# A change to a kernel

A Trainium2 kernel in raw Bass. Each change is traced through the code before it is run; then its result is given, and at the end why.

## The inputs

From the reference program:

~~~python
D_MODEL = 1024
BATCH = 1
SEQ = 256
DEPTH = 2
N_META = 16
GRID_W = 64
BLOCK = 128
FRONT_PAD = BLOCK - N_META
EPS = 1e-6
D_FF = 4 * D_MODEL
A_HEADS = 4
A_DK = 128
A_DV = 128
A_CHUNK = 64
A_CONV = 5
A_QKW = A_HEADS * A_DK
A_VW = A_HEADS * A_DV
B_HEADS = 8
B_KV = 2
B_HD = 64
B_WIN = 128
B_QW = B_HEADS * B_HD
B_KVW = B_KV * B_HD
C_HEADS = 8
C_KV = 2
C_HD = 128
C_QW = C_HEADS * C_HD
C_KVW = C_KV * C_HD
ROPE_THETA = 10000.0
MIX_AB = A_VW + B_QW
AB_SIZES = (A_QKW, A_QKW, A_VW, A_VW, 2 * A_HEADS, 2 * A_HEADS, B_QW, B_KVW, B_KVW)
IN_AB = sum(AB_SIZES)
IN_C = C_QW + 2 * C_KVW
N_MEM = 256
NEG_INF = -1e30
HEAD_DIM = 64
ROPE_DIM = HEAD_DIM // 4
ROPE_THETA_2 = 500000.0
A_HEADS_2 = 8
A_WIDTH = A_HEADS_2 * HEAD_DIM
MOBA_BLOCK = 256
MOBA_TOPK = 3
MOBA_QCHUNK = 32
B_GROUPS = 8
B_WIDTH = B_GROUPS * HEAD_DIM
GMLP_CHUNK = 128
GLA_HEADS = 4
GLA_DK = (D_MODEL // 2) // GLA_HEADS
GLA_DV = D_MODEL // GLA_HEADS
GLA_LOWRANK = 16
GLA_TAU = 16.0
GLA_CHUNK = 64
def setup_inputs(seed=0):
    out = dict(first_inputs(seed))
    for name, value in second_inputs(seed + 1).items():
        if name != "x":
            out[name + "_2"] = value
    return out
def setup_inputs(seed=0):
    import zlib
    import numpy as np
    out = dict(_drawn_inputs(seed))
    spreads = {}
    factors = {'attn_norm_g': 3.498,
     'a_out_norm_g': 5.881,
     'b_q_norm_g': 8.0,
     'b_k_norm_g': 8.0,
     'b_sink': 8.0,
     'c_q_norm_g': 8.0,
     'c_k_norm_g': 8.0,
     'norm_mix_2': 3.08,
     'norm_mem_q_2': 8.0,
     'norm_mem_kv_2': 8.0,
     'norm_ffn_2': 3.991,
     'ev_q_gain_2': 8.0,
     'ev_k_gain_2': 8.0,
     'ev_b_s_2': 8.0,
     'ev_ln_g_2': 8.0,
     'ev_ln_b_2': 8.0,
     'od_b_g_2': 8.0,
     'od_o_gain_2': 7.978,
     'xa_q_gain_2': 8.0,
     'xa_k_gain_2': 8.0}
    for name, (base, spread) in spreads.items():
        noise = np.random.default_rng([zlib.crc32(name.encode()), seed]).standard_normal(out[name].shape)
        drawn = base * np.exp(spread * noise) if base else spread * noise
        out[name] = jnp.asarray(drawn.astype(out[name].dtype))
    for name, factor in factors.items():
        out[name] = (out[name] * factor).astype(out[name].dtype)
    return out
~~~

## The kernel

This version passes the check below. Parts that the changes do not touch are left out, as marked.

~~~python
from contextlib import ExitStack
import numpy as np
import concourse.bass as bass
from concourse import mybir
F32, F32R, I32 = mybir.dt.float32, mybir.dt.float32r, mybir.dt.int32
ALU, ACT, AX = mybir.AluOpType, mybir.ActivationFunctionType, mybir.AxisListType
P = 128
D = 1024
KD = D // P
NMETA, SEQ, GRID_W = 16, 256, 64
T = NMETA + SEQ
REAL = slice(NMETA, T)
# ... lines 13 to 151 left out
def program(nc, w, out):
# ... lines 153 to 155 left out
    with ExitStack() as ctx:
# ... lines 157 to 176 left out
        work = sb("work", [P, 2656])
        att = sb("att", [P, 2128])
        mx = sb("mx", [P, 14304])
# ... lines 180 to 184 left out
        def area(tensor, at, *shape):
            n = int(np.prod(shape))
            ap = tensor[:, at:at + n]
            if len(shape) == 2:
                ap = ap.rearrange("p (a b) -> p a b", a=shape[0])
            if len(shape) == 3:
                ap = ap.rearrange("p (a b c) -> p a b c", a=shape[0], b=shape[1])
            return ap
# ... lines 193 to 206 left out
        ff_z, ff_s, ff_a = area(work, 0, 2, T), area(work, 544, 2, T), area(work, 1088, 2, T)
        hn_sq, hn_r, hn_n, hn_t = area(work, 0, 2, 512), area(work, 1024, 2, T), area(work, 1568, 2, T), area(work, 2112, 2, T)
# ... lines 209 to 214 left out
        x_rows, meta_rows = area(mx, 0, 2, D), area(mx, 2 * D, D)
        gain_rows, late_rows = area(mx, 3 * D, P), area(mx, 3 * D + P, P)
        mem_rows = area(mx, 8192, 2, D)
        PAD = T + 4
        xa = area(mx, 0, 12, PAD)
        v_tok, k_tok = area(mx, 0, 3, 4, P), area(mx, 1536, 3, 4, P)
        za = area(mx, 3312, 4, T)
        qb, kb, kdup, vb = area(mx, 4400, 4, T), area(mx, 5488, T), area(mx, 5760, 2, T), area(mx, 6304, 3, P)
        qkv = area(mx, 6688, 12, T)
        o_delta = qkv[:, 8:12]
        inner = area(mx, 9952, 2176 + 2176)
        qe_f, qe_b = area(mx, 5488, 1152), area(att, 0, 1152)
        state = area(mx, 4400, 2, 4, P)
# ... lines 228 to 230 left out
        dm = {chain: area(work, BLOCK * r, BLOCK) for r, chain in enumerate(CHAINS)}
# ... lines 232 to 241 left out
        kdec = {(0, 0): area(a_lo_f32, 0, BLOCK), (2, 1): area(a_lo_f32, BLOCK, BLOCK),
                (1, 0): area(work, 4 * BLOCK, BLOCK), (1, 1): area(squares[:].rearrange("p a t -> p (a t)"), 0, BLOCK)}
# ... lines 244 to 248 left out
        head_sq, head_cos, head_sin = area(att, 0, 2, SEQ), area(mx, 3584, 2, SEQ), area(mx, 4096, 2, SEQ)
        turn_cos, turn_sin = area(mx, 0, 2, SEQ), area(mx, 512, 2, SEQ)
        pair_p, pair_pt = area(att, 0, 4, SEQ), area(att, 1024, 8, P)
        pair_m, pair_nm, pair_den, pair_inv = (area(small, 720 + 4 * i, 2, 2) for i in range(4))
        pair_sq = area(work, 1568, 2, 2 * SEQ)
# ... lines 254 to 261 left out
        qc, kc, vc = area(mx, 0, 8, SEQ), area(mx, 2048, 2, T), area(mx, 2592, 3, SEQ)
        xk, xv, xq = area(mx, 0, 8, SEQ), area(mx, 2048, 2, D), area(mx, 4096, 8, SEQ)
        mq, mk, mv = area(mx, 4096, 4, SEQ), area(mx, 5120, 4, SEQ), area(mx, 6144, 2, BLOCK)
        gu, gv, gt = area(mx, 7168, 4, SEQ), area(mx, 8192, 2, BLOCK), area(mx, 9216, 2, BLOCK)
        ws_rows, ws_t = gt, area(mx, 10240, 8, P)
        ln_g, ln_b, b_s = area(mx, 11264, BLOCK), area(mx, 11776, BLOCK), area(mx, 12288, 4, P)
        cos_m, sin_m = area(mx, 12800, SEQ), area(mx, 13056, SEQ)
        angle = area(att, 0, 4, SEQ)
        pos_i = area(mx, 13312, SEQ)
        lq, lk, lv, lr = area(mx, 4096, 4, SEQ), area(mx, 5120, 4, SEQ), area(mx, 6144, 2, D), area(mx, 8192, 8, SEQ)
        la, lo_t = area(mx, 10240, 4, SEQ), area(mx, 11264, 8, SEQ)
        wg1, wg2 = area(small, 300, KD, 16), area(mx, 13312, BLOCK)
        scan_keep = area(mx, 13824, SEQ)
# ... lines 275 to 277 left out
        q_ext, l_tmp, ks_t = area(work, 0, 4, 5 * 64), area(work, 1536, 4, SEQ), lo_t[:, 0:4]
        g_mu, g_var, l_dec = area(small, 16, 16), area(small, 32, 16), area(small, 48, 4, 4)
        out_rows = area(mx, 0, 2, D)
        x_in, ident_in, cst_in, gains_in, rows_in, misc_in, late_in, mem_in, ws_in, wg_in = (
            sem(n) for n in "x_in ident_in cst_in gains_in rows_in misc_in late_in mem_in ws_in wg_in".split())
        raw_in = [sem("raw_in0"), sem("raw_in1")]
        high_split, low_split = sem("high_split"), sem("low_split")
        tile_summed, tile_read = sem("tile_summed"), sem("tile_read")
        turned, turn_read = sem("turned"), sem("turn_read")
        operand_high, operand_split = sem("operand_high"), sem("operand_split")
        squared, sum_added = sem("squared"), sem("sum_added")
        norm_summed, norm_ln, rs_ready = sem("norm_summed"), sem("norm_ln"), sem("rs_ready")
        rs_turned, rs_tok_ready = sem("rs_turned"), sem("rs_tok_ready")
        ff_ready, silu_ready = sem("ff_ready"), sem("silu_ready")
        hn_squared, hn_summed, hn_ln, hn_rs, hn_scaled = (
            sem(n) for n in "hn_squared hn_summed hn_ln hn_rs hn_scaled".split())
        hn_swapped, hn_roped, hn_gated = sem("hn_swapped"), sem("hn_roped"), sem("hn_gated")
        at_scored, at_biased, at_max, at_exp, at_prob = (
            sem(n) for n in "at_scored at_biased at_max at_exp at_prob".split())
        at_turned, at_copied, at_summed = sem("at_turned"), sem("at_copied"), sem("at_summed")
        query_squared, query_summed, query_scaled = sem("query_squared"), sem("query_summed"), sem("query_scaled")
        pair_scored, pair_max, pair_exp, pair_prob = sem("pair_scored"), sem("pair_max"), sem("pair_exp"), sem("pair_prob")
        pair_turned, pair_copied, pair_summed = sem("pair_turned"), sem("pair_copied"), sem("pair_summed")
# ... lines 301 to 307 stand in the diff
            "l_q l_qc l_qx l_off l_offc l_low l_lowc l_w_high l_w_low l_o l_oc l_qk l_scan rope_angle rope_sin silu_done silu_r ws_read "
            "ws_turned ").split()}
        landed_at, tile_at, wide, quarter_done, so_far = [], [0], [], [], [0, 0]
        for ph in phases.values():
            for i, loads in enumerate(ph.blocks):
                so_far[len(landed_at) % 2] += 16 * len(loads)
                landed_at.append(so_far[len(landed_at) % 2])
                wide.append(loads[0][0] is None)
                done = ph.done or ((2, 4, 6, 8) if wide[-1] else (2, 2, 4, 4) if i in ph.token_blocks else (1, 2, 3, 4))
                quarter_done.append([tile_at[-1] + n for n in done])
                tile_at.append(tile_at[-1] + (8 if wide[-1] else 4))
        LOOP_BLOCKS, LOOP_TILES, LOOP_LANDED, LOOP_UNITS = 4, 24, 32, 2
        def looped(count, per_iteration, g):
            return count if g is None else per_iteration * g + count
        def raw_quarter(b, q):
            slot = raw[:, b % 2]
            if wide[b]:
                slot = slot.rearrange("p (k two) n -> p k (two n)", two=2)
            n = (2 if wide[b] else 1) * P
            return slot[:, :, q * n:(q + 1) * n]
        def quarter(part, b, q):
            return part[:, q].rearrange("p (k n) -> p k n", n=(2 if wide[b] else 1) * P)
        def attention_out(operand, x):
# ... lines 331 to 339 left out
            return gt[:, c].rearrange("p (g i) -> p g i", g=4)
        EV_PAIRS = [(m, j) for m in range(2) for j in range(4)]
        queries_scaled = (5, 7)
        def od_fill(i):
            return 4 + 3 * i, 7 + 3 * i
        WINDOW_PAIRS, GATE_TILE = 8, 12
        WINDOW_UNITS = WINDOW_PAIRS + 1
        def pair_of(k):
            return k // 4 + 1, k % 4
        def pair_heads(i):
            return slice(64 * i, 64 * i + 64)
        def head_keys(i):
            return slice(1 + T * i, 1 + T * i + T)
        def head_blocks(i):
            first = 1 if i == 0 else SINK_KEYS + NMETA
            return [slice(first + c * P, first + (c + 1) * P) for c in range(2)]
        META_BLOCK = slice(SINK_KEYS - NMETA, SINK_KEYS + NMETA)
        def qkvz_bank(n):
            return tile_bank[n % 3]
        conv_part, conv_pair, conv_four = area(mx, 9952, 2, T), area(mx, 9952 + 2 * T, 2, T), area(mx, 9952 + 4 * T, 2, 4, T)
        def delta_sums(h):
            return tile_bank[h][:, 0:T] if h < 3 else b5[:, 0:T]
        def given_taps(c):
# ... lines 363 to 372 stand in the diff
        EARLY_PARTS = 4
        def part_bank(t):
            return b6 if t < EARLY_PARTS else tile_bank[t % 4]
        KEY_DECAYS, QUERY_DECAYS = ((0, 0), (2, 1), (1, 0), (1, 1)), ((0, 1), (1, 0), (1, 1), (2, 0))
        KEY_NORMS = ((1, 0), (1, 1), (2, 0), (0, 1))
        VALUES = ((0, 0), (2, 1), (1, 0), (1, 1), (2, 0), (0, 1))
        TOP = 6
        def prepared(chain):
            return PREPARED.index(chain) + 1
        def made(chain):
            return CHAINS.index(chain) + 1
        def products_order(chain):
            return FIRST.index(chain) + 1 if chain in FIRST else CHAINS.index(chain) + 3
        def chain_at(level, chain):
            return 4 * (level - 1) + CHAINS.index(chain) + 1
        def tokens_of(chain):
            s, e = TILES[chain[0]]
            return s, e, e - s
        def heads_of(n):
            return [slice(h * n, (h + 1) * n) for h in range(A_HEADS)]
        def first_bank(d, what):
            at_ = 64 * (3 * d + what % 3)
            return b7[:, at_:at_ + 64]
# ... lines 396 to 434 left out
        def delta_turns():
            for source in (8, 4):
                for m in range(3):
                    yield m, source
# ... lines 439 to 444 left out
        def _(sp):
# ... lines 446 to 448 left out
            def rows(target, at, n, source):
                sp.dma_start(target[at:at + n], source).then_inc(rows_in, 16)
# ... lines 451 to 462 left out
            def load(b, loads, g=None):
                if b >= 2:
                    sp.wait_ge(low_split, looped(4 * (b - 1), 4 * LOOP_BLOCKS, g))
                for into, width, source in loads:
                    chunks = source.shape[1]
# ... lines 468 to 472 left out
                    sp.dma_start(target, source).then_inc(raw_in[b % 2], 16)
# ... lines 474 to 490 left out
        def _(pe):
# ... lines 492 to 559 left out
            def norm_turn(source, starts, bank=b6):
# ... lines 561 to 563 left out
                for i, s in enumerate(starts):
                    mm = pe.transpose(bank[:, i * P:(i + 1) * P], source[:, s:s + P], ident)
# ... lines 566 to 739 left out
            def delta_keys(chain):
                s, e, n = tokens_of(chain)
                for h, hs in enumerate(heads_of(n)):
                    mm = pe.matmul(key_bank(chain)[0:n, hs], qkv[:, 4 + h, s:e], qkv[:, 4 + h, s:e], start=True, stop=True)
                mm.then_inc(M["d_gk"], 1)
            def delta_queries(chain):
                s, e, n = tokens_of(chain)
                pe.wait_ge(M["d_diff"], prepared(chain))
                pe.wait_ge(M["d_egr"], prepared(chain))
                for h, hs in enumerate(heads_of(n)):
                    mm = pe.matmul(query_bank(chain)[0:n, hs], qkv[:, 4 + h, s:e], qkv[:, h, s:e], start=True, stop=True)
                mm.then_inc(M["d_kq"], 1)
            def delta_first(chain):
# ... lines 753 to 757 left out
                for h, hs in enumerate(heads_of(n)):
                    pe.matmul(key_bank(chain)[0:n, hs], qkv[:, 4 + h, s:e], qkv[:, 4 + h, s:e], start=True, stop=True)
                for h, hs in enumerate(heads_of(n)):
                    mm = pe.matmul(query_bank(chain)[0:n, hs], qkv[:, 4 + h, s:e], qkv[:, h, s:e], start=True, stop=True)
# ... lines 762 to 861 left out
            def state_update(chain):
                n = tokens_of(chain)[2]
                pe.wait_ge(M["d_kdec"], KEY_DECAYS.index(chain) + 1)
# ... lines 865 to 894 left out
            def gated_delta():
                pe.wait_ge(M["d_copied"], 6)
# ... lines 897 to 1039 left out
            def turn_rows(banks, jobs):
# ... lines 1041 to 1043 left out
                for lo, rows, source in jobs:
                    mm = pe.transpose(banks[n % len(banks)][:, lo:lo + rows], source, ident[0:rows, 0:rows])
# ... lines 1046 to 1050 left out
            for k in range(KD):
# ... lines 1052 to 1054 left out
                for lo, rows, source in ((0, NMETA, meta_rows[0:NMETA, ks]), (NMETA, P, x_rows[:, 0, ks]), (NMETA + P, P, x_rows[:, 1, ks])):
                    mm = pe.transpose(chunk_bank(k)[:, lo:lo + rows], source, ident[0:rows, 0:rows])
# ... lines 1057 to 1089 left out
            mm.then_inc(M["ab_turned"], 1)
# ... lines 1091 to 1130 left out
                                           start=False, stop=c == 1)
                else:
                    for g, odd in ((0, 0), (0, 1), (1, 0), (1, 1)):
                        for c, (s, e) in enumerate(TILES):
                            by_head = win_pt[0:e - s, c].rearrange("p (h q) -> p h q", q=NMETA)
                            mm = pe.matmul(b7[pair_heads(odd), 32 * g:32 * g + 32].rearrange("p (h q) -> p h q", q=NMETA),
                                           vb[0:e - s, c, pair_heads(g)], by_head[:, 4 * g + odd:4 * g + 4:2], start=c == 0,
                                           stop=c == 2)
                mm.then_inc(at_summed, 1)
            def delta_sum(which):
                if which == KEYS:
                    pe.wait_ge(tile_read, tile_at[first_of("ab_out")])
                    pe.wait_ge(at_biased, WINDOW_PAIRS)
                else:
                    pe.wait_ge(M["d_ln"], 1)
                pe.wait_ge(M["d_sq"], which + 1)
                for h in range(A_HEADS):
                    mm = pe.matmul(delta_sums(h), ones, delta_sq[which][:, h], start=True, stop=True)
                mm.then_inc(M["d_qsum"], 1)
            turn_list = list(delta_turns())
            def delta_turn(i, m, source):
                s, e = TILES[m]
                if source == 4:
# ... lines 1154 to 1159 stand in the diff
                    mm = pe.transpose(tile_bank[i % 4][0:e - s, h * P:(h + 1) * P], qkv[:, source + h, s:e], ident)
                mm.then_inc(M["d_turned"], 1)
            def delta_decays():
                pe.wait_ge(M["d_gates"], 1)
                for c, (s, e) in enumerate(TILES):
                    n = e - s
                    for d in range(2):
                        mm = pe.matmul(tile_bank[3][0:n, 8 * c + 4 * d:8 * c + 4 * d + 4], table(("tri_f", "tri_b")[d])[0:n, 0:n],
                                       decay[0:n, c, 4 * d:4 * d + 4], start=True, stop=True)
                mm.then_inc(M["d_cum"], 1)
            for k in range(WINDOW_UNITS + 1):
                if k < WINDOW_UNITS and k != 7:
                    window_scores(k)
                if k < 7:
                    qkvz_tile(2 * k + 2)
                if k == 0:
                    pe.wait_ge(M["ab_turn_read"], 1)
                if k == 1:
                    pe.wait_ge(at_copied, 1)
                    delta_decays()
                if k == 8:
                    delta_sum(KEYS)
                if k >= 1:
# ... lines 1183 to 1185 left out
                if k == 1:
                    pe.wait_ge(M["d_cum_read"], 1)
# ... lines 1188 to 1192 left out
                if k == 8:
                    delta_sum(QUERIES)
            for i, (m, source) in enumerate(turn_list):
                delta_turn(i, m, source)
# ... lines 1197 to 1428 left out
        def _(act):
# ... lines 1430 to 1435 left out
            def split_high(b, q, g=None):
# ... lines 1437 to 1442 left out
                act.activation(quarter(w_hi, b, q), raw_quarter(b, q), ACT.Copy).then_inc(high_split, 1)
# ... lines 1444 to 1451 left out
            def finish_chunk(k, norm, ready, ts, source=None):
                f = fin[0]
                fin[0] += 1
                x = hidden[:, k, ts] if source is None else source
                act.wait_ge(*ready)
                act.activation(normed[0][:, k, ts], x, ACT.Copy, scale=gain(norm, k)).then_inc(operand_high, 1)
# ... lines 1458 to 1460 left out
                act.activation(squares[:, f % 2, ts], x, ACT.Square).then_inc(squared, 1)
# ... lines 1462 to 1469 left out
            def norm_steps(units, used=lambda v, i: (hn_scaled, v - 1), banks=(b4, b5)):
                base = hn[0]
                def square(i):
                    source, columns, _, tokens, wait = units[i]
# ... lines 1474 to 1477 left out
                    act.activation(hn_sq[:, v % 2, 0:columns], source, ACT.Square).then_inc(hn_squared, 1)
# ... lines 1479 to 1507 left out
            def query_square(target, source, wait):
# ... lines 1509 to 1512 left out
                act.activation(target, source, ACT.Square).then_inc(query_squared, 1)
            def query_scale(target, source, mean, count):
                act.wait_ge(query_summed, count)
                link(act.activation(target, source, ACT.Ln, bias=eps, scale=mean))
                act.activation(target, target, ACT.Exp, scale=-0.5).then_inc(query_scaled, 1)
            def attention(units, between=None):
# ... lines 1519 to 1531 left out
                def copy(i):
# ... lines 1533 to 1538 left out
                    while c < len(rows):
# ... lines 1540 to 1542 left out
                        ins = act.activation(at_pt[0:rows[c], v % 2, c:e, 0:x["nq"]],
                                             turn_bank(x, v)[0:rows[c], c * P:e * P].rearrange("p (c q) -> p c q", q=P)[:, :, 0:x["nq"]],
                                             ACT.Copy)
                        c = e
                    ins.then_inc(at_copied, 1)
                def result(i):
                    x, v = units[i], base + i
                    act.wait_ge(at_summed, v + 1)
                    act.activation(attention_out(product[0], x), attention_bank(x, v), ACT.Copy).then_inc(operand_high, 1)
# ... lines 1552 to 1572 left out
            def pair_copy(v):
# ... lines 1574 to 1577 left out
                act.activation(pair_pt[:, v % 2 * 4:v % 2 * 4 + n], b6[:, 0:n * P].rearrange("p (c q) -> p c q", q=P), ACT.Copy)\
                    .then_inc(pair_copied, 1)
            def pair_result(v):
                m, j = EV_PAIRS[v]
                act.wait_ge(pair_summed, v + 1)
                act.activation(product[0][:, j, 16 + m * P:16 + (m + 1) * P], b7[:, 0:P], ACT.Copy).then_inc(operand_high, 1)
# ... lines 1584 to 1589 left out
            def mlp_relu(name, norm, ts):
                first, base, f0 = phases[name].first, op[0], ff[0]
                def up(b, unit, g=None):
                    for t in range(4):
                        act.wait_ge(ff_ready, looped(f0 + 4 * unit + t + 1, 4 * LOOP_UNITS, g))
                        act.activation(product[0][:, 4 * (unit % 2) + t, ts], ff_a[:, t % 2, ts], ACT.Copy).then_inc(operand_high, 1)
# ... lines 1596 to 1617 left out
            def mlp_swiglu(name, norm, ts):
                b, n = phases[name].first, ts.stop - ts.start
                for i in range(D_FF2 // HALF):
                    for t in range(4):
                        if t < 2:
                            act.wait_ge(tile_read, tile_at[b] + t + 1)
                            act.activation(ff_s[:, t, 0:n], ff_z[:, t, 0:n], ACT.Silu).then_inc(silu_ready, 1)
                        else:
                            ff[0] += 1
                            act.wait_ge(ff_ready, ff[0])
                            act.activation(product[0][:, 2 * (i % 4) + t - 2, ts], ff_a[:, t - 2, 0:n], ACT.Copy)\
# ... lines 1629 to 1636 left out
                log_and_exp()
                closing_down(b, norm, ts)
            def log_and_exp():
                nc.scalar.preload_act_table_set("natural_log_exp_and_others")
            for i, name in enumerate(("attn_norm_g", "mlp_norm_g", "norm_mix_2", "norm_mem_q_2", "norm_mem_kv_2", "norm_ffn_2")):
                act.dma_start(gain_rows[16 * i:16 * i + 16], w[name].rearrange("l (k p) -> (l k) p", p=P)).then_inc(gains_in, 16)
            log_and_exp()
            def first_high(k):
                act.wait_ge(turned, k + 2)
                act.activation(u_hi[:, k], chunk_bank(k)[:, 0:T], ACT.Copy, scale=gain("attn0", k)).then_inc(operand_high, 1)
                op[0] += 1
            def first_square(k):
# ... lines 1649 to 1653 left out
                act.activation(squares[:, f % 2], hidden[:, k], ACT.Square).then_inc(squared, 1)
# ... lines 1655 to 1673 left out
            for g in range(2):
                act.activation(kdup[0:64, g, 0:SEQ], kb[64 * g:64 * g + 64, REAL], ACT.Copy)
                act.activation(kdup[0:64, g, SEQ:T], kb[64 * g:64 * g + 64, 0:NMETA], ACT.Copy)
                ins = act.activation(kdup[64:128, g], kb[64 * g:64 * g + 64], ACT.Copy)
            ins.then_inc(M["kv_dup"], 1)
            for odd in range(2):
                ins = act.activation(q_meta[64:128, odd:8:2], qb[64 * odd:64 * odd + 64, :, 0:NMETA], ACT.Copy)
# ... lines 1681 to 1683 left out
            act.wait_ge(M["d_first"], 1)
# ... lines 1685 to 1687 left out
            act.activation(d_tmp2, d_tmp2, ACT.Ln, bias=ones[:, 0:1]).then_inc(M["d_gate_exp"], 1)
# ... lines 1689 to 1697 left out
            def window_copies(k):
# ... lines 1699 to 1701 left out
                if k < WINDOW_PAIRS:
                    act.activation(win_pt[:, 0:4], b6[:].rearrange("p (c q) -> p c q", q=P), ACT.Copy)
                    ins = act.activation(win_pt[0:2 * NMETA, 4], tile_bank[3][0:2 * NMETA, 0:P], ACT.Copy)
                else:
                    act.activation(win_pt[0:NMETA, 0], b6[0:NMETA, 0:P], ACT.Copy)
                    ins = act.activation(win_pt[:, 1:3], b6[:, P:3 * P].rearrange("p (c q) -> p c q", q=P), ACT.Copy)
                ins.then_inc(at_copied, 1)
            def window_result(k):
                act.wait_ge(at_summed, k + 1)
                if k < WINDOW_PAIRS:
                    m, j = pair_of(k)
                    ins = act.activation(product[0][:, 4 + j, slice(*TILES[m])], b7[:, 0:P], ACT.Copy)
                else:
                    ins = act.activation(product[0][:, 4:8, 0:NMETA], b7[:, 0:4 * NMETA].rearrange("p (c q) -> p c q", q=NMETA),
                                         ACT.Copy)
                ins.then_inc(operand_high, 1)
                op[0] += 1
            def delta_logs(which):
                act.wait_ge(M["d_qsum"], which + 1)
                for h in range(A_HEADS):
                    ins = act.activation(delta_r[which][:, h], delta_sums(h), ACT.Ln, bias=eps)
                ins.then_inc(M["d_ln"], 1)
                act.wait_ge(M["d_ln"], which + 1)
                act.activation(delta_r[which], delta_r[which], ACT.Exp, scale=-0.5).then_inc(M["d_rs"], 1)
            def next_split(c):
                split_high(ab + 1 + c // 4, c % 4)
            def conv_products(c):
                act.wait_ge(tile_read, tile_at[ab] + c + 1)
                if c >= 4:
                    act.wait_ge(M["conv_done"], 8 if c == 10 else c - 3)
                for j in range(given_taps(c)):
# ... lines 1733 to 1738 stand in the diff
                if k < 6:
                    conv_products(2 * k)
                if k < WINDOW_UNITS:
                    window_exponents(k)
                if k < 6:
                    next_split(2 * k + 2)
                if k == 2:
                    act.wait_ge(M["d_cum_read"], 1)
                    act.activation(necc[0:NMETA, 0], gcc[0:NMETA, 0], ACT.Exp)
                    act.activation(necc[:, 1:3], gcc[:, 1:3], ACT.Exp).then_inc(M["d_gate_exp"], 1)
                if k == 8:
                    delta_logs(KEYS)
                if k >= 1:
                    window_result(k - 1)
                if k < 6:
                    next_split(2 * k + 3)
# ... lines 1755 to 1777 stand in the diff
                act.wait_ge(M["d_diff"], prepared(chain))
                act.activation(dm[chain][0:n, 0:4 * n], dm[chain][0:n, 0:4 * n], ACT.Exp).then_inc(M["d_dm"], 1)
                if chain in KEY_DECAYS:
                    ins = act.activation(kdf[0:n, c, dh], d_tmp[0:n, c, dh], ACT.Exp)
                if chain in KEY_DECAYS and chain in QUERY_DECAYS:
                    rows = row_bank(chain)[:, 0:4 * n].rearrange("p (h i) -> p h i", h=4)
                    act.activation(egl[:, c, dh], rows[:, :, last_token(chain)], ACT.Exp)
                if chain in QUERY_DECAYS:
                    ins = act.activation(decayed_queries(c, d), row_bank(chain)[:, 0:4 * n], ACT.Exp)
                ins.then_inc(M["d_egr"], 1)
            def first_copy(level):
                for d in range(2):
                    act.wait_ge(M["f_w"], 2 * level)
                    act.activation(wt[0, d][0:NMETA], first_bank(d, 3)[0:NMETA], ACT.Copy, scale=-1.0).then_inc(M["f_w_copied"], 1)
            def gather_blocks(chain):
                act.wait_ge(M["d_nn"], prepared(chain))
                for block in tiles():
                    ins = act.activation(xt_tiles[chain][block], nn[chain][block].rearrange("p (h i) -> p h i", h=4)[:, :, block],
                                         ACT.Copy, scale=-1.0)
                ins.then_inc(M["d_blocks"], 1)
            r0, r1, r2, r3 = CHAINS
            decays(r0)
# ... lines 1800 to 1811 left out
            for level in range(1, TOP + 1):
                for chain in CHAINS:
# ... lines 1814 to 1816 left out
                    ins = act.activation(wt[chain][rows, 0:HALF], bank[rows, 0:HALF], ACT.Copy, scale=-1.0)
                    ins.then_inc(M["d_w_copied"], 1)
                if level == TOP - 1:
                    for r, chain in enumerate(CHAINS):
                        act.wait_ge(M["d_y"], r + 1)
                        for rows, cols in off_blocks(chain[1], 32):
                            at_ = cols.start % TILE
                            ins = act.activation(inverse(chain)[rows].rearrange("p (h i) -> p h i", h=4)[:, :, cols],
                                                 CHAIN_BANKS[chain][0][rows, 0:HALF].rearrange("p (h i) -> p h i", h=4)
                                                 [:, :, at_:at_ + 32], ACT.Copy)
# ... lines 1827 to 1831 left out
            for i, chain in enumerate(KEY_NORMS):
# ... lines 1833 to 1836 left out
                act.activation(wk[chain][:, 0:n], WK_BANKS[chain][:, 0:n], ACT.Copy, scale=-1.0).then_inc(M["d_wk_copied"], 1)
            act.wait_ge(M["d_o1"], 1)
            act.activation(o_delta[:, :, TILES[1][0]:TILES[1][1]], O_BANKS[1][:].rearrange("p (h i) -> p h i", h=4), ACT.Copy)\
                .then_inc(M["d_o_read"], 1)
            act.wait_ge(tile_read, tile_at[phases["ab_qkvz"].first] + 16)
            act.activation(za, za, ACT.Silu).then_inc(M["silu_r"], 1)
            log_and_exp()
            def gated_norms(units, chunk_of, fill=None, first=None):
                chunks, g0, per = list(chunk_of), gated[0], len(chunk_of) // len(units)
                def high(i):
                    for c in chunks[i * per:(i + 1) * per]:
                        gated[0] += 1
                        act.wait_ge(hn_gated, gated[0])
                        act.activation(product[0][:, c, gts], hn_t[:, (gated[0] - 1) % 2, 0:gts.stop - gts.start], ACT.Copy)\
# ... lines 1851 to 1869 left out
            def memory_square(k):
# ... lines 1871 to 1874 left out
                act.activation(squares[:, f % 2, 0:SEQ], memory[:, k], ACT.Square).then_inc(squared, 1)
# ... lines 1876 to 1907 left out
            for layer in range(2):
                def memory_operand(chunks=range(KD)):
                    for k in chunks:
                        act.activation(product[0][:, k, 0:SEQ], memory[:, k], ACT.Copy, scale=gain(f"memkv{layer}", k))\
# ... lines 1912 to 1919 left out
                if layer == 0:
# ... lines 1921 to 1936 left out
                    log_and_exp()
# ... lines 1938 to 1950 left out
                    def gate_norm(k):
                        if k == 2:
                            act.wait_ge(M["g_stat"], 1)
                            act.wait_ge(M["ws_turned"], 2)
                            act.activation(gt, gv, ACT.Square).then_inc(M["g_sq"], 1)
# ... lines 1956 to 1972 left out
                    for c in range(2):
                        act.wait_ge(M["g_read"], c + 1)
                        act.activation(product[0][:, 4:8, 16 + c * P:16 + (c + 1) * P], g_out(c), ACT.Copy)\
                            .then_inc(operand_high, 1)
                        op[0] += 1
                else:
                    first = tile_at[phases["od_in"].first]
                    act.activation(wg1_hi, wg1, ACT.Copy).then_inc(M["l_w_high"], 1)
                    def linear_step(n):
# ... lines 1982 to 1994 left out
                        if n == 14:
                            act.wait_ge(M["l_q"], 1)
                            act.activation(q_ext.rearrange("p h (c t) -> p h c t", t=64)[:, :, 0:4:3],
                                           lq[:, :, 64:192].rearrange("p h (c t) -> p h c t", t=64), ACT.Copy)\
                                .then_inc(M["l_qc"], 1)
                        if n == 18:
                            for m in range(2):
# ... lines 2002 to 2004 left out
                                act.activation(att_a[0:64, hs, 64:256], bank[0:64, :, 0:192], ACT.Copy)
                                act.activation(att_a[64:128, hs, 128:256], bank[64:128, :, 64:192], ACT.Copy)
                                act.activation(att_b[0:64, hs, 64:128], bank[0:64, :, 192:256], ACT.Copy)\
# ... lines 2008 to 2010 left out
                        if n in (21, 22):
                            for h in range(2 * (n - 21), 2 * (n - 21) + 2):
                                act.wait_ge(M["l_o"], h + 1)
                                act.activation(lo_t[:, 2 * h:2 * h + 2], (b7, b4, b5, b6)[h][:].rearrange("p (r t) -> p r t", r=2),
                                               ACT.Copy).then_inc(M["l_oc"], 1)
# ... lines 2016 to 2019 left out
                    act.activation(lr, lr, ACT.Silu).then_inc(M["silu_r"], 1)
                    log_and_exp()
# ... lines 2022 to 2062 left out
        def _(dve):
# ... lines 2064 to 2083 left out
            def low_part(target, source, high):
                op[0] += 1
                dve.wait_ge(operand_high, op[0])
                dve.tensor_tensor(target, source, high.bitcast(F32), ALU.subtract).then_inc(operand_split, 1)
            def finish_low(k, norm, ts, source=None):
# ... lines 2089 to 2115 left out
            def head_norms(units, rope=None, gate=None, ts=slice(0, T), between=None, fill=None):
                base, r0, n = hn[0], ropes[0], len(units)
                chunk = [0]
                def scale(i):
# ... lines 2120 to 2124 left out
                    for source, g, target in zip(sources, gains_, targets):
                        w_ = source.shape[1]
                        if rope is not None:
                            target = hn_n[:, (r0 + i) % 2, 0:w_]
                        ins = dve.scalar_tensor_tensor(target, source, g, hn_r[:, v % 2, 0:w_], ALU.mult, ALU.mult)
# ... lines 2130 to 2139 left out
                def gate_source(i):
                    dve.wait_ge(hn_squared, base + i + 1)
                    sources, gains_, targets = units[i]
                    for k, (source, g, target) in enumerate(zip(sources, gains_, targets)):
                        ins = dve.scalar_tensor_tensor(target, source, g, gate[i * len(sources) + k], ALU.mult, ALU.mult)
# ... lines 2145 to 2197 left out
                        dve.tensor_scalar(at_nm[q, s], at_m[q, s], x["scale"], -1.0, ALU.mult, ALU.mult).then_inc(at_max, 1)
# ... lines 2199 to 2355 left out
            def last_conv():
                link(dve.tensor_scalar(qkv[:, 11], xa[:, 11, 0:T], col("conv", 11), None, ALU.mult))
                for j in range(1, 5):
                    ins = dve.scalar_tensor_tensor(qkv[:, 11], xa[:, 11, j:j + T], col("conv", 12 * j + 11), qkv[:, 11],
# ... lines 2360 to 2362 left out
                ins.then_inc(M["conv_last"], 1)
# ... lines 2364 to 2389 left out
            dve.wait_ge(M["ab_turned"], 1)
# ... lines 2391 to 2397 left out
            dve.tensor_copy(hab[:, 1:3], b7[:, 16:48].rearrange("p (m d) -> p m d", m=2)).then_inc(M["ab_turn_read"], 1)
# ... lines 2399 to 2401 left out
            dve.tensor_tensor(d_tmp, hab[:, :, 8:16], dt_bias.unsqueeze(1).to_broadcast([P, 3, 8]), ALU.add)\
                .then_inc(M["d_first"], 1)
            def window_logits(k):
# ... lines 2405 to 2407 left out
                if k < WINDOW_PAIRS:
# ... lines 2409 to 2415 left out
                    heads = 2
                else:
# ... lines 2418 to 2421 left out
                    heads = 1
                ins.then_inc(at_biased, 1)
                dve.wait_ge(at_biased, k + 1)
                dve.tensor_reduce(win_nm[:, s, 0:heads], win_s[:, s, 0:heads * SINK_KEYS].rearrange("p (i c) -> p i c", i=heads),
                                  AX.X, ALU.max, negate=True).then_inc(at_max, 1)
            def window_normalise(k):
                s, heads = k % 2, 2 if k < WINDOW_PAIRS else 1
                dve.wait_ge(at_exp, k + 1)
                link(dve.reciprocal(win_inv[:, s, 0:heads], win_den[:, s, 0:heads]))
                for i in range(heads):
                    probs = win_s[:, s, head_keys(i)]
                    ins = dve.tensor_scalar(probs, probs, win_inv[:, s, i:i + 1], None, ALU.mult)
                ins.then_inc(at_prob, 1)
            def window_low(k):
                if k < WINDOW_PAIRS:
                    m, j = pair_of(k)
                    ts = slice(*TILES[m])
                    low_part(product[1][:, 4 + j, ts], b7[:, 0:P], product[0][:, 4 + j, ts])
                else:
                    low_part(product[1][:, 4:8, 0:NMETA], b7[:, 0:4 * NMETA].rearrange("p (c q) -> p c q", q=NMETA),
                             product[0][:, 4:8, 0:NMETA])
            def delta_gates():
                dve.wait_ge(M["d_gate_exp"], 1)
                link(dve.tensor_scalar(beta, beta, 1.0, None, ALU.add))
                dve.reciprocal(beta, beta)
                dve.wait_ge(M["d_first"], 1)
                link(dve.scalar_tensor_tensor(d_tmp2, d_tmp, 0.0, d_tmp2, ALU.max, ALU.add))
                link(dve.tensor_scalar(d_tmp2, d_tmp2, -1.0, None, ALU.mult))
                dve.tensor_tensor(decay, d_tmp2, neg_a.unsqueeze(1).to_broadcast([P, 3, 8]), ALU.mult)\
                    .then_inc(M["d_gates"], 1)
# ... lines 2452 to 2460 stand in the diff
                    window_logits(k)
                if k < 8:
                    qkvz_step(2 * k + 1)
                if k < WINDOW_UNITS:
                    window_normalise(k)
                if k == 1:
                    dve.wait_ge(M["d_cum"], 1)
                    dve.tensor_copy(gcc[0:NMETA, 0], tile_bank[3][0:NMETA, 0:8])
                    dve.tensor_copy(gcc[:, 1:3], tile_bank[3][:, 8:24].rearrange("p (c h) -> p c h", c=2)).then_inc(M["d_cum_read"], 1)
                if k < 7:
                    qkvz_step(2 * k + 2)
                if k == 8:
                    delta_norm(KEYS)
                if k >= 1:
                    window_low(k - 1)
                if k == 0:
# ... lines 2477 to 2482 stand in the diff
            def by_head(ap):
                return ap.rearrange("p (h i) -> p h i", h=4)
            def key_columns(chain):
                c, d = chain
                return tokens_of(chain)[2], c, slice(4 * d, 4 * d + 4)
            def differences(chain):
                n, c, dh = key_columns(chain)
                d = chain[1]
                if c:
                    dve.wait_ge(M["d_rows"], made(chain))
                else:
                    dve.wait_ge(M["f_ready"], 2)
                rows = row_bank(chain)[0:n, 0:4 * n]
                if chain in KEY_DECAYS:
                    dve.tensor_tensor(d_tmp[0:n, c, dh], by_head(rows)[:, :, last_token(chain)], gcc[0:n, c, dh], ALU.subtract)
                for h, hs in enumerate(heads_of(n)):
                    ins = dve.scalar_tensor_tensor(dm[chain][0:n, hs], rows[:, hs], gcc[0:n, c, 4 * d + h:4 * d + h + 1],
                                                   table(("neg_f", "neg_b")[d])[0:n, 0:n], ALU.subtract, ALU.add)
                ins.then_inc(M["d_diff"], 1)
            def key_products(chain):
                n, c, dh = key_columns(chain)
                d = chain[1]
                dve.wait_ge(M["d_dm"], prepared(chain))
                if c:
                    dve.wait_ge(M["d_gk"], 1 if chain[0] == 2 else 2)
                else:
                    dve.wait_ge(M["d_egr"], prepared(FIRST[1]))
# ... lines 2510 to 2543 left out
            def turn_identity(chain):
                r = CHAINS.index(chain)
                dve.wait_ge(M["d_tiles"], r + 1)
                dve.wait_ge(M["d_blocks"], r + 1)
# ... lines 2548 to 2979 left out
        def _(pool):
# ... lines 2981 to 2996 left out
            def misc(target, source):
                pool.dma_start(target, source).then_inc(misc_in, 16)
# ... lines 2999 to 3008 left out
            for c in range(11):
                pool.wait_ge(M["conv_given"], c + 1)
                for j in range(1, 5):
                    if given_taps(c) <= j + 1 < 5:
                        pool.tensor_tensor(conv_part[:, (j + 1) % 2], xa[:, c, j + 1:j + 1 + T],
                                           col("conv", 12 * (j + 1) + c).to_broadcast([P, T]), ALU.mult)
                    part = given_part(c, j) if j < given_taps(c) else conv_part[:, j % 2]
                    ins = pool.tensor_tensor(qkv[:, c], qkv[:, c], part, ALU.add)
                    if j < 4:
                        link(ins)
                ins.then_inc(M["conv_done"], 1)
            def by_head(ap):
                return ap.rearrange("p (h i) -> p h i", h=4)
            def identity_tiles(chain):
                pool.memset(inverse(chain), 0.0)
                pool.tensor_copy(x_tiles[chain], early_table("eye").unsqueeze(1).to_broadcast([P, 4, TILE])).then_inc(M["d_tiles"], 1)
            def decay_queries(chain):
                s, e, n = tokens_of(chain)
                q = by_head(decayed_queries(*chain))
                pool.wait_ge(M["d_egr"], prepared(chain))
                pool.tensor_tensor(q, q, qkv[:, 0:4, s:e], ALU.mult).then_inc(M["d_qe"], 1)
            def weigh_keys(target, chain, weights, done):
                (c, d), n = chain, tokens_of(chain)[2]
                pool.wait_ge(M["d_egr"], prepared(chain))
                pool.tensor_tensor(by_head(target[chain][0:n]), k_tok[0:n, c],
# ... lines 3034 to 3039 stand in the diff
            for chain in QUERY_DECAYS:
                decay_queries(chain)
            pool.wait_ge(M["d_gate_exp"], 2)
            pool.wait_ge(M["d_copied"], 6)
            for chain in KEY_NORMS:
                weigh_keys(kn, chain, necc, M["d_kn"])
            for chain in KEY_DECAYS:
                weigh_keys(kdec, chain, kdf, M["d_kdec"])
            for d in range(2):
                pool.wait_ge(M["d_s_read"], d + 1)
                pool.tensor_tensor(by_head(next_state[d]), state[:, d],
                                   egl[:, 1, 4 * d:4 * d + 4].unsqueeze(2).to_broadcast([P, 4, P]), ALU.mult)\
                    .then_inc(M["d_s_kept"], 1)
            add_squares()
            pool.dma_start(mem_rows, w["mem_2"][0].rearrange("(m p) d -> p m d", p=P)).then_inc(mem_in, 16)
            def later(target, source):
                pool.dma_start(target, source).then_inc(late_in, 16)
            later(ln_g, w["ev_ln_g_2"].rearrange("o g d -> (o g d)").partition_broadcast(P))
            later(ln_b, w["ev_ln_b_2"].rearrange("o g d -> (o g d)").partition_broadcast(P))
            for half in range(2):
                later(b_s[64 * half:64 * half + 64],
                      w["ev_b_s_2"][0].rearrange("(t two) i -> two t i", two=2)[half].partition_broadcast(64))
            later(pos_i.bitcast(I32), w["positions_2"].rearrange("o t -> (o t)").partition_broadcast(P))
# ... lines 3063 to 3093 left out
~~~

## The check

Each version is built for the chip and then run in the instruction-level simulator with its race detector on. The run must end, and the outputs must be finite and agree with the reference within bounds. A version can fail by a data race, a semaphore race, a deadlock, NaN or inf, wrong values, a read of memory that it has not written, or a refusal by the build. The simulator fills memory that was never written with NaN and refuses most reads of bytes that still belong to an earlier tile.

## Change 1, to the kernel above

~~~diff
--- before.py
+++ after.py
@@ -301,7 +301,7 @@
         query_swapped, query_turned, turn_gained = sem("query_swapped"), sem("query_turned"), sem("turn_gained")
         dve_step, act_step, pool_step, out_sent = sem("dve_step"), sem("act_step"), sem("pool_step"), sem("out_sent")
         M = {n: sem(n) for n in (
-            "ab_turned ab_turn_read conv_given conv_done conv_last d_blocks d_copied d_cum d_cum_read d_diff d_dm d_egr d_first d_gate_exp d_gates d_gk d_kdec "
+            "ab_turned ab_turn_read conv_given conv_done conv_last delta_tanh d_blocks d_copied d_cum d_cum_read d_diff d_dm d_egr d_first d_gate_exp d_gates d_gk d_kdec "
             "d_kn d_kq d_ln d_n d_nn d_o1 d_o d_o_read d_qe d_rows d_s d_s_kept d_s_read d_tiles d_turned d_v d_vnew d_w d_w_copied d_wk "
             "d_wk_copied d_x d_x5 d_x6 d_xt d_y d_yt f_ready f_t f_w f_w_copied f_x f_xt f_y "
             "q_meta sink_meta d_sq d_qsum d_rs d_normed g_ln g_mixed g_n g_read g_sq g_stat gelu kv_dup l_att l_attc l_e1 l_exp l_gate l_ks "
@@ -363,10 +363,11 @@
             return 5 if c % 2 or c == 10 else 2
         def given_part(c, j):
             return conv_four[:, c // 2 % 2, j - 1] if given_taps(c) == 5 else conv_pair[:, c // 2 % 2]
-        KEYS, QUERIES = 0, 1
+        KEYS, QUERIES, VALUE_HEADS = 0, 1, 2
         delta_sq = {KEYS: area(work, 0, 4, T), QUERIES: area(mx, 9952, 4, T)}
         delta_r = {KEYS: area(work, 4 * T, 4, T), QUERIES: area(mx, 9952 + 4 * T, 4, T)}
-        delta_heads = {KEYS: qkv[:, 4:8], QUERIES: qkv[:, 0:4]}
+        delta_heads = {KEYS: qkv[:, 4:8], QUERIES: qkv[:, 0:4], VALUE_HEADS: qkv[:, 8:12]}
+        delta_tanh = {KEYS: area(work, 4 * T, 4, T), QUERIES: area(mx, 9952 + 4 * T, 4, T), VALUE_HEADS: area(mx, 9952 + 8 * T, 4, T)}
         PREPARED = CHAINS[0:2] + FIRST + CHAINS[2:]
         CHAIN_BANKS = dict(zip(CHAINS, ((tile_bank[0], tile_bank[1]), (tile_bank[2], tile_bank[3]), (b4, b6), (b5, b7))))
         KEY_BANKS = {2: tile_bank[1], 1: tile_bank[3]}
@@ -1154,6 +1155,7 @@
                     pe.wait_ge(M["d_normed"], 1)
                 else:
                     pe.wait_ge(M["d_ln"], 2)
+                    pe.wait_ge(M["silu_done"], 3)
                 if i >= 4:
                     pe.wait_ge(M["d_copied"], i - 3)
                 for h in range(A_HEADS):
@@ -1733,6 +1735,7 @@
                     ins = act.activation(given_part(c, j) if j else qkv[:, c], xa[:, c, j:j + T], ACT.Copy,
                                          scale=col("conv", 12 * j + c))
                 ins.then_inc(M["conv_given"], 1)
+            nc.scalar.preload_act_table_set("exp_and_others")
             for k in range(WINDOW_UNITS + 1):
                 if k == 0:
                     next_split(1)
@@ -1755,23 +1758,24 @@
                 if k < 5:
                     conv_products(2 * k + 1)
                 if k == 7:
-                    act.wait_ge(M["silu_done"], 1)
                     for which in (KEYS, QUERIES):
-                        act.activation(delta_sq[which], delta_heads[which], ACT.Square).then_inc(M["d_sq"], 1)
+                        act.wait_ge(M["silu_done"], which + 1)
+                        act.activation(delta_sq[which], delta_heads[which], ACT.Square, scale=0.5).then_inc(M["d_sq"], 1)
+                    log_and_exp()
                 if k < WINDOW_UNITS:
                     window_copies(k)
                 if k == 6:
                     act.wait_ge(M["conv_done"], 11)
                     act.wait_ge(M["conv_last"], 1)
-                    act.activation(qkv, qkv, ACT.Silu).then_inc(M["silu_done"], 1)
-                    log_and_exp()
+                    for which in (KEYS, QUERIES, VALUE_HEADS):
+                        act.activation(delta_tanh[which], delta_heads[which], ACT.Tanh, scale=0.5).then_inc(M["delta_tanh"], 1)
                 if k == 8:
                     delta_logs(QUERIES)
             for i, (m, source) in enumerate(delta_turns()):
                 n = TILES[m][1] - TILES[m][0]
                 act.wait_ge(M["d_turned"], i + 1)
                 act.activation((v_tok if source == 8 else k_tok)[0:n, m], tile_bank[i % 4][0:n, 0:4 * P].rearrange(
-                    "p (h d) -> p h d", h=4), ACT.Copy).then_inc(M["d_copied"], 1)
+                    "p (h d) -> p h d", h=4), ACT.Copy, scale=0.5 if source == 8 else 1.0).then_inc(M["d_copied"], 1)
             def decays(chain):
                 (c, d), n = chain, tokens_of(chain)[2]
                 dh = slice(4 * d, 4 * d + 4)
@@ -2452,9 +2456,13 @@
             def delta_norm(which):
                 heads = delta_heads[which].rearrange("p h t -> p (h t)")
                 dve.wait_ge(M["d_rs"], which + 1)
-                dve.scalar_tensor_tensor(heads, heads, P ** -0.5 if which == QUERIES else 1.0,
+                dve.scalar_tensor_tensor(heads, heads, 0.5 * P ** -0.5 if which == QUERIES else 0.5,
                                          delta_r[which].rearrange("p h t -> p (h t)"), ALU.mult, ALU.mult)\
                     .then_inc(M["d_normed"], 1)
+            def double_silu(which):
+                dve.wait_ge(M["delta_tanh"], which + 1)
+                dve.scalar_tensor_tensor(delta_heads[which], delta_tanh[which], 1.0, delta_heads[which], ALU.add, ALU.mult)\
+                    .then_inc(M["silu_done"], 1)
             dve.wait_ge(M["sink_meta"], 1)
             for k in range(WINDOW_UNITS + 1):
                 if k < WINDOW_UNITS:
@@ -2477,6 +2485,11 @@
                     delta_gates()
                 if k == 5:
                     last_conv()
+                if k == 7:
+                    double_silu(KEYS)
+                    double_silu(QUERIES)
+                if k == 8:
+                    double_silu(VALUE_HEADS)
                 if k == 8:
                     delta_norm(QUERIES)
             dve.wait_ge(M["d_cum_read"], 1)
@@ -3034,6 +3047,7 @@
                                    weights[0:n, c, 4 * d:4 * d + 4].unsqueeze(2).to_broadcast([n, 4, P]), ALU.mult)\
                     .then_inc(done, 1)
             pool.wait_ge(M["conv_done"], 11)
+            pool.wait_ge(M["silu_done"], 3)
             pool.wait_ge(tile_read, tile_at[phases["ab_qkvz"].first] + 16)
             for chain in CHAINS:
                 identity_tiles(chain)
~~~

### Trace

**Step 1. Hunks in order.**
- Names: one more semaphore, `delta_tanh`, in `M`.
- Areas: `VALUE_HEADS = 2`; `delta_heads` gains `qkv[:, 8:12]`; `delta_tanh` is KEYS `work` 4T, QUERIES `mx` 9952+4T, VALUE_HEADS `mx` 9952+8T.
- PE: the value turns also wait `silu_done` 3.
- ACT: a table preload ahead of the window loop; at k=7 Squares with scale 0.5 behind `silu_done` 1 and 2, then `log_and_exp()`; at k=6 three Tanh replace one Silu; value copies get scale 0.5.
- DVE: `delta_norm` constants halved; `double_silu` added at k=7 (two) and k=8 (one).
- Pool: `silu_done` 3 awaited before `identity_tiles`.

**Step 2. Arithmetic.** `double_silu` gives (tanh(x/2)+1)·x = 2·silu(x). The Square with scale 0.5 gives silu², so `delta_r` is unchanged. `delta_norm` multiplies 2·silu by 0.5 (or `0.5 * P ** -0.5`), giving the old result. Values are doubled in `qkv[:, 8:12]`, and `v_tok` is copied with 0.5; `k_tok` keeps 1.0 and is turned after `d_normed` 1, hence already halved. The printed readers of chunks 8..11 are the turns and later the `o_delta` writes. The factors balance. At x = -10 the sum 1+tanh cancels, but the absolute error is near 1e-6, small beside the heads it joins.

**Step 3. Bounds.** T = 272. KEYS is work 1088..2176 of 2656. QUERIES is mx 11040..12128, VALUE_HEADS 12128..13216, inside `mx` of 14304. Each has shape [128, 4, 272], matching the heads. All operands are fp32 in SBUF, and the immediate 1.0 is an ordinary scalar, so the DVE form is legal.

**Step 4. Does a Tanh overwrite live conv scratch?** `conv_four` covers 9952+4T to 9952+12T in two slots of 4T. For c=10, c//2%2 = 1, so it uses 9952+8T to 12T, exactly the value area; c=9 uses the other slot. Pool reads these. ACT at k=6 executes `act.wait_ge(M["conv_done"], 11)` first, and that count comes from the last add of c=10. `delta_sq[QUERIES]`, over `conv_part` and `conv_pair`, comes later still. Closed.

**Step 5. Is work 4T..8T free at the end of k=6 rather than at k=8?** The printed occupants include `hn_r` and `hn_t` before the window, and `delta_r[KEYS]`, `dm` and `kdec` after it. The earlier head norms end in DVE results preceding `last_conv`, and ACT has waited `conv_last`. The `dm` writer is DVE, after its own `double_silu`. The placement of `win_s` and `win_pt` is left out. The old code already writes work 0..4T at k=7 and 4T..8T at k=8 while window units are live; no printed line puts a window buffer there.

**Step 6. Inputs of the Tanh.** Chunks 0..10 are finished by Pool (`conv_done` 11) and chunk 11 by DVE at k=5 (`conv_last`). `double_silu` reads the same chunks behind `delta_tanh` 1, 2, 3, and these increments follow ACT's waits, so Pool's writes are ordered before DVE through ACT.

**Step 7. Same-engine hazards on DVE.** The Trainium skill's VectorE page says that the pipeline drain does not make a same-engine read after write safe. `delta_norm(KEYS)` reads `qkv[:, 4:8]`, which `double_silu(KEYS)` wrote. It waits `d_rs` 1, which follows `d_qsum` 1, `d_sq` 1 and `silu_done` 1: a completion chain. For QUERIES, `d_rs` 2 follows `d_sq` 2 and `silu_done` 2. The two k=7 calls touch separate heads.

**Step 8. Overwrites of the tanh areas.** `delta_logs(KEYS)` writes `delta_r[KEYS]`, the same bytes as its tanh. Its wait on `d_qsum` 1 passes through `d_sq` 1, which ACT issued after `silu_done` 1, so DVE has finished reading. QUERIES likewise with count 2. The value area is not a `delta_r`; Pool, which memsets `inverse` and fills `x_tiles` (exact places left out), now waits `silu_done` 3. ACT's later writes pass through `d_diff`, which DVE posts after the loop.

**Step 9. Can ACT at k=7 and DVE deadlock?** ACT stops at `act.wait_ge(M["silu_done"], which + 1)` before `window_copies(7)`. DVE reaches `double_silu(KEYS)` after `window_logits(7)`, `qkvz_step(15)`, `window_normalise(7)` and `window_low(6)`.
- `window_normalise(7)` needs `at_exp` 8; ACT runs `window_exponents(7)` earlier in k=7.
- `window_low(6)` needs `window_result(6)`, also earlier in ACT's k=7. Its `at_summed` 7 needs copies(6), which ACT issues in k=6 ahead of the Tanh.
- `qkvz_step(15)`: where PE issues tile 15 is left out. The turn of unit 7 needs `at_prob` 8, which DVE posts after step 15, so in the passing code tile 15 and the scores of unit 7 precede that turn; they cannot need copies(7), which follows the turn.
- `delta_tanh` 1 and 2 come at the end of ACT's k=6.

No cycle is found.

**Step 10. k=8 and after.** PE runs `delta_sum(KEYS)` on `d_sq` 1; ACT runs logs(KEYS), then `window_result(7)`. DVE passes `delta_norm(KEYS)`, `window_low(7)`, then `double_silu(VALUE_HEADS)` on `delta_tanh` 3, long posted, then `delta_norm(QUERIES)`. PE's wait for `silu_done` 3 comes after its window loop, and DVE needs no turn before that point. Pool's new wait comes after its convolution work, and no printed step of the window loop needs Pool's later work. No hang.

**Step 11. Semaphores.** `silu_done` reaches 1, 2, 3 from DVE alone, `delta_tanh` 1, 2, 3 from ACT alone, each from an in-order engine, and nothing clears either. Every printed wait on `silu_done` was rewritten or added to match. One more semaphore is a small growth; the total cannot be formed.

**Step 12. Tables.** The skill's ScalarE page lists tanh beside exp in `exp_and_others` and says that cheap fillers are in every set. Window Exp and Copy, the k=2 Exp and the k=6 Tanh therefore fit. `log_and_exp()` after the Squares restores the set with Ln before `delta_logs(KEYS)` at k=8; Exp there is also covered.

**Step 13. PE value turns.** They read `qkv[:, 8+h]` after `silu_done` 3 and write `tile_bank[i % 4]` after `d_ln` 2, the read of `delta_sums`. `v_tok` and `k_tok` lie over `xa`, which the convolution no longer reads.

**Step 14. Weighing.** No fault was found. The riskiest new access is the earlier write of `delta_tanh[KEYS]` into work 4T..8T; on the printed lines `conv_last` orders it after the earlier DVE users, and `d_qsum` 1 protects it from `delta_r`. Residual doubt lies in omitted placements. The forecast is a pass.

Verdict before the run: it passes the check (chance of passing: 87 in 100).

### Result

The version passed the check. It also gave the right result on a Trainium2 chip.

## Why change 1 passed

A near version failed with a data race:

~~~text
RaceCondition: Single-core race (core 0)
WRITE(mx) without proper synchronization with prior op WRITE(mx) which is Activation instruction #157, but this WRITE is only synchronized with Activation instructions through #152.
Prior Instruction I-12798 : ACT Activation out=[dt.float32@mx_set+12128:[[14304, 128], [1, 1088]]] in=[dt.float32@mx_set+8864:[[14304, 128], [1, 1088]], 0, 0.5, 0] func=ActivationFunctionType.Tanh  update:S[delta_tanh]++1
Current Instruction I-19524 :  PL Memset out=[dt.float32@mx_set+12256:[[14304, 128], [1, 512]]] mode=Const constant=0 
~~~

From that version to this one:

~~~diff
--- before.py
+++ after.py
@@ -3048,4 +3048,5 @@
                     .then_inc(done, 1)
             pool.wait_ge(M["conv_done"], 11)
+            pool.wait_ge(M["silu_done"], 3)
             pool.wait_ge(tile_read, tile_at[phases["ab_qkvz"].first] + 16)
             for chain in CHAINS:
~~~

The easiest place to break was the third tanh area, `area(mx, 9952 + 8 * T, 4, T)`. ACT writes mx 12128 to 13216 there at k=6, and DVE reads it only at k=8, in `double_silu(VALUE_HEADS)`. Pool later clears `inverse(chain)` in the same range.

The near version lacked `pool.wait_ge(M["silu_done"], 3)`. Pool then had `conv_done` 11 and the `tile_read` wait. The first counts Pool's own convolution work, which comes before the Tanh; neither covers the third Tanh. The message shows it: ACT wrote [1, 1088] at 12128 (`update:S[delta_tanh]++1`), a Pool Memset wrote [1, 512] at 12256, and Pool was synchronised only through Activation #152, while the Tanh was #157. Columns 12256 to 12768 lie inside 12128 to 13216.

With the line, Pool starts after DVE's third `silu_done`. DVE posts that after waiting for `delta_tanh` 3, so the Tanh's write and DVE's read of it are both complete. The rule comes from the message and the code: overlapping writes on different engines need a semaphore chain from the first's completion to the second's start.

The old kernel's Silu wrote `qkv` in place, so this area had no ACT tanh write to protect.

The trace in hindsight. The forecast was right. Step 8 decided it: Pool "now waits `silu_done` 3", though the exact places of `inverse` were left out, and it did not compute the overlap that the message gives. Step 14 ranked the KEYS area in `work` as riskiest; the near version's run shows a fault in the value area instead. Steps 5, 8 and 9 rested partly on left-out lines: window buffers, `inverse`, and the issue of tile 15. The pass settles, for the simulator, the doubts over placement and deadlock; the stated chip run gave the right result.

To carry over. When in-place work is split so that one engine fills scratch and another reads it later, check every engine that next writes those bytes for a wait on the reader's completion, not only on the work that preceded the scratch write.
